# Timing of PSUM evacuation after the up, wo2_p and mup groups of a two-block fp32 transformer kernel, with group names on the accumulator banks

A Trainium2 kernel in Tile, reviewed for correctness before it was run.

## The reference

~~~python
import jax, jax.numpy as jnp
from jax import lax
import numpy as np
D_MODEL = 2048
BATCH = 1
SEQ = 256
DEPTH = 1
HEAD_DIM = 64
N_HEADS_SWA = 16
N_KV_SWA = 2
N_HEADS_FOX = 16
WINDOW = 128
BLOCK = 128
D_FF = 5632
CONV_WIDTH = 3
EPS = 1e-6
D_SWA = N_HEADS_SWA * HEAD_DIM
D_KV_SWA = N_KV_SWA * HEAD_DIM
D_FOX = N_HEADS_FOX * HEAD_DIM
D_MIX = D_SWA + D_FOX
D_IN = D_SWA + 2 * D_KV_SWA + 3 * D_FOX + N_HEADS_FOX
def rmsnorm(x, g):
    xf = x.astype(jnp.float32)
    y = xf * lax.rsqrt(jnp.mean(xf * xf, axis=-1, keepdims=True) + EPS)
    return (y * g.astype(jnp.float32)).astype(x.dtype)
def alibi_slopes(n):
    return jnp.asarray(2.0 ** (-8.0 * np.arange(1, n + 1) / n), dtype=jnp.float32)
def swa_sink_attention(q, k, v, sinks):
    B, S, H, D = q.shape
    KV = k.shape[2]
    G = H // KV
    nB = S // BLOCK
    scale = 1.0 / np.sqrt(D)
    qb = q.reshape(B, nB, BLOCK, KV, G, D)
    def band(t):
        tp = jnp.pad(t, ((0, 0), (BLOCK, 0), (0, 0), (0, 0)))[:, :S]
        return jnp.concatenate([tp.reshape(B, nB, BLOCK, KV, D), t.reshape(B, nB, BLOCK, KV, D)], axis=2)
    kb, vb = band(k), band(v)
    s = jnp.einsum('bnqkgd,bnskd->bnkgqs', qb, kb).astype(jnp.float32) * scale
    q_loc = BLOCK + jnp.arange(BLOCK)
    k_loc = jnp.arange(2 * BLOCK)
    dist = (q_loc[:, None] - k_loc[None, :]).astype(jnp.float32)
    blk_start = jnp.arange(nB) * BLOCK - BLOCK
    k_abs = blk_start[:, None] + k_loc[None, :]
    mask = (dist >= 0)[None] & (dist < WINDOW)[None] & (k_abs >= 0)[:, None, :]
    slopes = alibi_slopes(H).reshape(KV, G)
    s = s - slopes[:, :, None, None] * dist
    s = jnp.where(mask[None, :, None, None], s, -jnp.inf)
    sink = sinks.astype(jnp.float32).reshape(KV, G)[None, None, :, :, None, None]
    m = jnp.maximum(jnp.max(s, axis=-1, keepdims=True), sink)
    p = jnp.exp(s - m)
    p = p / (jnp.sum(p, axis=-1, keepdims=True) + jnp.exp(sink - m))
    o = jnp.einsum('bnkgqs,bnskd->bnqkgd', p.astype(v.dtype), vb)
    return o.reshape(B, S, H, D)
def forgetting_attention(q, k, v, log_f):
    B, S, H, D = q.shape
    nB = S // BLOCK
    scale = 1.0 / np.sqrt(D)
    c = lax.cumsum(log_f, axis=1)
    cT = jnp.transpose(c, (0, 2, 1))
    qb = jnp.moveaxis(q.reshape(B, nB, BLOCK, H, D), 1, 0)
    cb = jnp.moveaxis(cT.reshape(B, H, nB, BLOCK), 2, 0)
    k_pos = jnp.arange(S)
    def one_block(args):
        q_blk, c_blk, n = args
        s = jnp.einsum('bqhd,bshd->bhqs', q_blk, k).astype(jnp.float32) * scale
        s = s + c_blk[..., None] - cT[:, :, None, :]
        q_pos = n * BLOCK + jnp.arange(BLOCK)
        s = jnp.where((q_pos[:, None] >= k_pos[None, :])[None, None], s, -jnp.inf)
        p = jax.nn.softmax(s, axis=-1)
        return jnp.einsum('bhqs,bshd->bqhd', p.astype(v.dtype), v)
    o = lax.map(one_block, (qb, cb, jnp.arange(nB)))
    return jnp.moveaxis(o, 0, 1).reshape(B, S, H, D)
def causal_dwconv(u, w, b):
    S = u.shape[1]
    up = jnp.pad(u, ((0, 0), (CONV_WIDTH - 1, 0), (0, 0)))
    y = b
    for kk in range(CONV_WIDTH):
        y = y + up[:, kk:kk + S] * w[kk]
    return y
def first_inputs(seed: int = 0) -> dict:
    key = jax.random.key(seed)
    ks = jax.random.split(key, 17)
    f32 = jnp.float32
    nrm = lambda k, shape, s: jax.random.normal(k, shape, f32) * s
    gain = lambda k, n: 1.0 + 0.05 * jax.random.normal(k, (DEPTH, n), f32)
    return {
        "x": jax.random.normal(ks[0], (BATCH, SEQ, D_MODEL), f32),
        "pre_mix_g": gain(ks[1], D_MODEL),
        "w_in": nrm(ks[2], (DEPTH, D_MODEL, D_IN), D_MODEL ** -0.5),
        "b_forget": 2.0 + 0.5 * jax.random.normal(ks[3], (DEPTH, N_HEADS_FOX), f32),
        "sinks": nrm(ks[4], (DEPTH, N_HEADS_SWA), 1.0),
        "grp_swa_g": gain(ks[5], D_SWA),
        "grp_fox_g": gain(ks[6], D_FOX),
        "w_out": nrm(ks[7], (DEPTH, D_MIX, D_MODEL), D_MIX ** -0.5),
        "post_mix_g": gain(ks[8], D_MODEL),
        "pre_ffn_g": gain(ks[9], D_MODEL),
        "w_up": nrm(ks[10], (DEPTH, D_MODEL, 2 * D_FF), D_MODEL ** -0.5),
        "conv_w": nrm(ks[11], (DEPTH, CONV_WIDTH, 2 * D_FF), CONV_WIDTH ** -0.5),
        "conv_b": nrm(ks[12], (DEPTH, 2 * D_FF), 0.02),
        "w_down": nrm(ks[13], (DEPTH, D_FF, D_MODEL), D_FF ** -0.5),
        "post_ffn_g": gain(ks[14], D_MODEL),
    }
def first_block(x, pre_mix_g, w_in, b_forget, sinks, grp_swa_g, grp_fox_g, w_out, post_mix_g,
              pre_ffn_g, w_up, conv_w, conv_b, w_down, post_ffn_g):
    B, S, _ = x.shape
    cuts = np.cumsum([D_SWA, D_KV_SWA, D_KV_SWA, D_FOX, D_FOX, D_FOX])
    for l in range(DEPTH):
        h = rmsnorm(x, pre_mix_g[l])
        proj = h @ w_in[l]
        q_a, k_a, v_a, q_b, k_b, v_b, f_b = jnp.split(proj, cuts, axis=-1)
        o_a = swa_sink_attention(q_a.reshape(B, S, N_HEADS_SWA, HEAD_DIM),
                                 k_a.reshape(B, S, N_KV_SWA, HEAD_DIM),
                                 v_a.reshape(B, S, N_KV_SWA, HEAD_DIM), sinks[l])
        log_f = jax.nn.log_sigmoid(f_b.astype(jnp.float32) + b_forget[l].astype(jnp.float32))
        o_b = forgetting_attention(q_b.reshape(B, S, N_HEADS_FOX, HEAD_DIM),
                                   k_b.reshape(B, S, N_HEADS_FOX, HEAD_DIM),
                                   v_b.reshape(B, S, N_HEADS_FOX, HEAD_DIM), log_f)
        o_a = rmsnorm(o_a.reshape(B, S, D_SWA), grp_swa_g[l])
        o_b = rmsnorm(o_b.reshape(B, S, D_FOX), grp_fox_g[l])
        mix = jnp.concatenate([o_a, o_b], axis=-1) @ w_out[l]
        x = x + rmsnorm(mix, post_mix_g[l])
        h = rmsnorm(x, pre_ffn_g[l])
        u = causal_dwconv(h @ w_up[l], conv_w[l], conv_b[l])
        gate, val = jnp.split(u, 2, axis=-1)
        y = (jax.nn.gelu(gate, approximate=True) * val) @ w_down[l]
        x = x + rmsnorm(y, post_ffn_g[l])
    return x
CTX_LEN = 256
GRID_W = 64
N_Q_HEADS = D_MODEL // (2 * HEAD_DIM)
N_KV_HEADS = N_Q_HEADS // 4
ATTN_WIDTH = N_Q_HEADS * HEAD_DIM
KV_WIDTH = N_KV_HEADS * HEAD_DIM
POOL_WINDOWS = (2, 4, 8, 16)
POOL_GROUPS = len(POOL_WINDOWS)
POOL_WIDTH = D_MODEL - ATTN_WIDTH
POOL_GROUP_DIM = POOL_WIDTH // POOL_GROUPS
MIX_WIDTH = ATTN_WIDTH + POOL_WIDTH
IN_WIDTH = ATTN_WIDTH + 2 * KV_WIDTH + POOL_WIDTH
D_FF_2 = 4 * D_MODEL
ROPE_BASE = 10000.0
N_MOD = 6
NEG_INF = -1e30
def rms_norm(x, w):
    xf = x.astype(jnp.float32)
    y = xf * lax.rsqrt(jnp.mean(xf * xf, axis=-1, keepdims=True) + EPS)
    return (y * w.astype(jnp.float32)).astype(x.dtype)
def ada_modulation(cond, w, b):
    m = jax.nn.silu(cond) @ w + b
    return jnp.split(m[..., None, :], N_MOD, axis=-1)
def modulate(h, shift, scale):
    return h * (1.0 + scale) + shift
def split_projection(p):
    B, L, _ = p.shape
    q, k, v, u = jnp.split(p, [ATTN_WIDTH, ATTN_WIDTH + KV_WIDTH, ATTN_WIDTH + 2 * KV_WIDTH], axis=-1)
    return (q.reshape(B, L, N_Q_HEADS, HEAD_DIM), k.reshape(B, L, N_KV_HEADS, HEAD_DIM),
            v.reshape(B, L, N_KV_HEADS, HEAD_DIM), u)
def axial_positions(seq_len):
    rows = seq_len // GRID_W
    row = jnp.broadcast_to(jnp.arange(rows)[:, None], (rows, GRID_W)).reshape(-1)
    col = jnp.broadcast_to(jnp.arange(GRID_W)[None, :], (rows, GRID_W)).reshape(-1)
    return row, col
def rope_2d(x, row, col):
    half = HEAD_DIM // 2
    inv_freq = ROPE_BASE ** (-jnp.arange(0, half, 2, dtype=jnp.float32) / half)
    def rot(xa, pos):
        ang = pos.astype(jnp.float32)[:, None] * inv_freq[None, :]
        cos = jnp.cos(ang)[None, :, None, :]
        sin = jnp.sin(ang)[None, :, None, :]
        x1, x2 = jnp.split(xa, 2, axis=-1)
        return jnp.concatenate([x1 * cos - x2 * sin, x1 * sin + x2 * cos], axis=-1)
    xf = x.astype(jnp.float32)
    out = jnp.concatenate([rot(xf[..., :half], row), rot(xf[..., half:], col)], axis=-1)
    return out.astype(x.dtype)
def latent_window_attention(q, k, v, k_ctx, v_ctx, sink):
    B, L, H, D = q.shape
    G = H // N_KV_HEADS
    nb = L // BLOCK
    scale = HEAD_DIM ** -0.5
    qb = q.reshape(B, nb, BLOCK, N_KV_HEADS, G, D)
    pad = ((0, 0), (BLOCK, BLOCK), (0, 0), (0, 0))
    kp = jnp.pad(k, pad).reshape(B, nb + 2, BLOCK, N_KV_HEADS, D)
    vp = jnp.pad(v, pad).reshape(B, nb + 2, BLOCK, N_KV_HEADS, D)
    kb = jnp.concatenate([kp[:, :-2], kp[:, 1:-1], kp[:, 2:]], axis=2)
    vb = jnp.concatenate([vp[:, :-2], vp[:, 1:-1], vp[:, 2:]], axis=2)
    s_win = jnp.einsum('bnqhgd,bnkhd->bhgnqk', qb, kb).astype(jnp.float32) * scale
    blk = jnp.arange(nb)[:, None, None] * BLOCK
    qpos = blk + jnp.arange(BLOCK)[None, :, None]
    kpos = blk - BLOCK + jnp.arange(3 * BLOCK)[None, None, :]
    valid = (jnp.abs(qpos - kpos) <= WINDOW) & (kpos >= 0) & (kpos < L)
    s_win = jnp.where(valid, s_win, NEG_INF)
    s_ctx = jnp.einsum('bnqhgd,bchd->bhgnqc', qb, k_ctx).astype(jnp.float32) * scale
    s_sink = jnp.broadcast_to(sink.astype(jnp.float32).reshape(N_KV_HEADS, G)[None, :, :, None, None, None],
                              s_win.shape[:-1] + (1,))
    p = jax.nn.softmax(jnp.concatenate([s_win, s_ctx, s_sink], axis=-1), axis=-1)
    n_win = 3 * BLOCK
    n_ctx = k_ctx.shape[1]
    p_win = p[..., :n_win].astype(v.dtype)
    p_ctx = p[..., n_win:n_win + n_ctx].astype(v.dtype)
    out = (jnp.einsum('bhgnqk,bnkhd->bnqhgd', p_win, vb)
           + jnp.einsum('bhgnqc,bchd->bnqhgd', p_ctx, v_ctx))
    return out.reshape(B, L, H * D)
def context_attention(q, k, v, sink):
    B, C, H, D = q.shape
    G = H // N_KV_HEADS
    qg = q.reshape(B, C, N_KV_HEADS, G, D)
    s = jnp.einsum('bqhgd,bkhd->bhgqk', qg, k).astype(jnp.float32) * (HEAD_DIM ** -0.5)
    s_sink = jnp.broadcast_to(sink.astype(jnp.float32).reshape(N_KV_HEADS, G)[None, :, :, None, None],
                              s.shape[:-1] + (1,))
    p = jax.nn.softmax(jnp.concatenate([s, s_sink], axis=-1), axis=-1)[..., :C].astype(v.dtype)
    out = jnp.einsum('bhgqk,bkhd->bqhgd', p, v)
    return out.reshape(B, C, H * D)
def multiscale_pool(u, pool_w, pool_scale):
    B, L, _ = u.shape
    uf = u.astype(jnp.float32)
    csum = jnp.pad(jnp.cumsum(uf, axis=1), ((0, 0), (1, 0), (0, 0)))
    t = jnp.arange(L)
    outs = []
    for g, w in enumerate(POOL_WINDOWS):
        lo = jnp.clip(t - w // 2, 0, L)
        hi = jnp.clip(t - w // 2 + w, 0, L)
        cs = csum[..., g * POOL_GROUP_DIM:(g + 1) * POOL_GROUP_DIM]
        mean = (cs[:, hi] - cs[:, lo]) / (hi - lo).astype(jnp.float32)[None, :, None]
        outs.append(mean - uf[..., g * POOL_GROUP_DIM:(g + 1) * POOL_GROUP_DIM])
    pooled = jnp.stack(outs, axis=2)
    mixed = jnp.einsum('blgc,gcd->blgd', pooled, pool_w.astype(jnp.float32)).reshape(B, L, POOL_WIDTH)
    return (mixed * pool_scale.astype(jnp.float32)).astype(u.dtype)
def squared_relu_mlp(h, w_up, w_down):
    return jnp.square(jax.nn.relu(h @ w_up)) @ w_down
def second_inputs(seed: int = 0) -> dict:
    key = jax.random.key(seed)
    ks = jax.random.split(key, 18)
    f32 = jnp.float32
    nrm = lambda k, shape, s: jax.random.normal(k, shape, f32) * s
    return {
        "x": nrm(ks[0], (BATCH, SEQ, D_MODEL), 1.0),
        "c": nrm(ks[1], (BATCH, D_MODEL), 1.0),
        "ctx": nrm(ks[2], (BATCH, CTX_LEN, D_MODEL), 1.0),
        "c_ctx": nrm(ks[3], (D_MODEL,), 1.0),
        "norm_attn_w": 1.0 + nrm(ks[4], (DEPTH, D_MODEL), 0.02),
        "norm_mlp_w": 1.0 + nrm(ks[5], (DEPTH, D_MODEL), 0.02),
        "w_ada": nrm(ks[6], (DEPTH, D_MODEL, N_MOD * D_MODEL), 0.5 * D_MODEL ** -0.5),
        "b_ada": nrm(ks[7], (DEPTH, N_MOD * D_MODEL), 0.02),
        "w_in": nrm(ks[8], (DEPTH, D_MODEL, IN_WIDTH), D_MODEL ** -0.5),
        "attn_sink": nrm(ks[9], (DEPTH, N_Q_HEADS), 1.0),
        "pool_w": nrm(ks[10], (DEPTH, POOL_GROUPS, POOL_GROUP_DIM, POOL_GROUP_DIM), POOL_GROUP_DIM ** -0.5),
        "pool_scale": 1.0 + nrm(ks[11], (DEPTH, POOL_WIDTH), 0.1),
        "w_out": nrm(ks[12], (DEPTH, MIX_WIDTH, D_MODEL), MIX_WIDTH ** -0.5),
        "w_mlp_up": nrm(ks[13], (DEPTH, D_MODEL, D_FF_2), D_MODEL ** -0.5),
        "w_mlp_down": nrm(ks[14], (DEPTH, D_FF_2, D_MODEL), D_FF_2 ** -0.5),
        "final_norm_w": 1.0 + nrm(ks[15], (D_MODEL,), 0.02),
    }
def second_block(x, c, ctx, c_ctx, norm_attn_w, norm_mlp_w, w_ada, b_ada, w_in, attn_sink,
              pool_w, pool_scale, w_out, w_mlp_up, w_mlp_down, final_norm_w):
    seq_len = x.shape[1]
    row, col = axial_positions(seq_len)
    for layer in range(DEPTH):
        sh_a, sc_a, g_a, sh_m, sc_m, g_m = ada_modulation(c, w_ada[layer], b_ada[layer])
        csh_a, csc_a, cg_a, csh_m, csc_m, cg_m = ada_modulation(c_ctx, w_ada[layer], b_ada[layer])
        h = modulate(rms_norm(x, norm_attn_w[layer]), sh_a, sc_a)
        hc = modulate(rms_norm(ctx, norm_attn_w[layer]), csh_a, csc_a)
        q, k, v, u = split_projection(h @ w_in[layer])
        qc, kc, vc, uc = split_projection(hc @ w_in[layer])
        q = rope_2d(q, row, col)
        k = rope_2d(k, row, col)
        attn = latent_window_attention(q, k, v, kc, vc, attn_sink[layer])
        pool = multiscale_pool(u, pool_w[layer], pool_scale[layer])
        x = x + g_a * (jnp.concatenate([attn, pool], axis=-1) @ w_out[layer])
        hm = modulate(rms_norm(x, norm_mlp_w[layer]), sh_m, sc_m)
        x = x + g_m * squared_relu_mlp(hm, w_mlp_up[layer], w_mlp_down[layer])
        if layer < DEPTH - 1:
            attn_c = context_attention(qc, kc, vc, attn_sink[layer])
            pool_c = multiscale_pool(uc, pool_w[layer], pool_scale[layer])
            ctx = ctx + cg_a * (jnp.concatenate([attn_c, pool_c], axis=-1) @ w_out[layer])
            hcm = modulate(rms_norm(ctx, norm_mlp_w[layer]), csh_m, csc_m)
            ctx = ctx + cg_m * squared_relu_mlp(hcm, w_mlp_up[layer], w_mlp_down[layer])
    return rms_norm(x, final_norm_w)
def setup_inputs(seed=0):
    out = dict(first_inputs(seed))
    for name, value in second_inputs(seed + 1).items():
        if name != "x":
            out[name + "_2"] = value
    return out
def reference(
    x, pre_mix_g, w_in, b_forget, sinks, grp_swa_g, grp_fox_g, w_out, post_mix_g, pre_ffn_g,
    w_up, conv_w, conv_b, w_down, post_ffn_g, c_2, ctx_2, c_ctx_2, norm_attn_w_2, norm_mlp_w_2,
    w_ada_2, b_ada_2, w_in_2, attn_sink_2, pool_w_2, pool_scale_2, w_out_2, w_mlp_up_2,
    w_mlp_down_2, final_norm_w_2,
):
    x = first_block(
        x, pre_mix_g, w_in, b_forget, sinks, grp_swa_g, grp_fox_g, w_out, post_mix_g, pre_ffn_g,
        w_up, conv_w, conv_b, w_down, post_ffn_g,
    )
    return second_block(
        x, c_2, ctx_2, c_ctx_2, norm_attn_w_2, norm_mlp_w_2, w_ada_2, b_ada_2, w_in_2,
        attn_sink_2, pool_w_2, pool_scale_2, w_out_2, w_mlp_up_2, w_mlp_down_2, final_norm_w_2,
    )
_drawn_inputs = setup_inputs
def setup_inputs(seed=0):
    import zlib
    import numpy as np
    out = dict(_drawn_inputs(seed))
    spreads = {}
    factors = {'conv_b': 3.515,
     'ctx_2': 6.005,
     'norm_attn_w_2': 8.0,
     'norm_mlp_w_2': 8.0,
     'b_ada_2': 2.928,
     'attn_sink_2': 8.0,
     'pool_scale_2': 4.858,
     'final_norm_w_2': 2.91}
    for name, (base, spread) in spreads.items():
        noise = np.random.default_rng([zlib.crc32(name.encode()), seed]).standard_normal(out[name].shape)
        drawn = base * np.exp(spread * noise) if base else spread * noise
        out[name] = __import__('jax').numpy.asarray(drawn.astype(out[name].dtype))
    for name, factor in factors.items():
        out[name] = (out[name] * factor).astype(out[name].dtype)
    return out
~~~

## The kernel before

This version deadlocked:

~~~text
DeadlockException: Deadlock detected!
Tile b675_5763 (needed by I-5771, InstMatmult from kernel.py::34) is waiting for a slot of tag 'b' of pool 'ps' (bufs=8); all of that tag's slots are held by b612_5065, b614_5067, b651_5592, b652_5593, b653_5594, b654_5595, b673_5761, b674_5762.
Tile hi678_5783 (needed by I-5785, InstTensorCopy from kernel.py::127) is waiting for a slot of tag 'hi' of pool 'w' (bufs=4); all of that tag's slots are held by hi665_5695, hi666_5713, hi671_5753, hi672_5757.
Tile raw679_5804 (needed by I-5805, InstDMACopy from kernel.py::391) is waiting for a slot of tag 'raw' of pool 'raw' (bufs=4); all of that tag's slots are held by raw664_5693, raw669_5734, raw670_5751, raw677_5780.
If the tiles on a line above must be live at the same time, raise bufs= for their tag or give some of them another tag.
  line 1096, in kernel: with tile.TileContext(nc) as tc:
~~~

Parts that the change does not touch are left out, as marked.

~~~python
import numpy as np
import concourse.bass as bass
import concourse.tile as tile
from concourse import mybir
F32 = mybir.dt.float32
F32R = mybir.dt.float32r
AF = mybir.ActivationFunctionType
ALU = mybir.AluOpType
AX = mybir.AxisListType
D = 2048
T = 256
DFF1 = 5632
DFF2 = 8192
EPS = 1e-6
NEG = -1e30
VEC = {}
_n = 0
for _name, _w in (("pre_mix", 16), ("pre_ffn", 16), ("n_attn", 16), ("n_mlp", 16), ("g_swa", 8), ("g_fox", 8),
                  ("p_scale", 8), ("c", 32), ("b_ada", 96), ("conv", 352)):
    VEC[_name] = (_n, _n + _w)
    _n += _w
NVEC = _n
class Meter:
    def __init__(self, engine, cost):
        self.engine, self.cost, self.work = engine, cost, 0.0
    def __getattr__(self, name):
        f = getattr(self.engine, name)
        def call(*args, **kw):
            out = kw["out"] if "out" in kw else args[0]
            n = 1
            for w in out.shape[1:]:
                n *= w
            self.work += self.cost(name, n, args)
            return f(*args, **kw)
        return call
def pe_cost(name, n, args):
    if name == "transpose":
        return 0.131
    if args[1].dtype == F32R:
        return max(n, 256) / 2400
    k, m = args[1].shape[0], args[1].shape[-1]
    return max(n / 600, 0.11) / (2 if m <= 64 else 1)
def dve_cost(name, n, args):
    return 0.06 + n / (1920 if name in ("tensor_scalar", "tensor_copy") else 960)
class Group:
    def __init__(self, name, nk, width, load, banks, xs, conv=None, before=None, prep=None, after=None, side=None, done=None):
        self.name, self.nk, self.width, self.load, self.banks, self.xs = name, nk, width, load, banks, xs
        self.conv, self.before, self.prep, self.after, self.side, self.done = conv, before, prep, after, side, done
        self.kpc = max(1, 1024 // width)
        self.nb = nk // (2 * self.kpc)
def a_banks(nf, col0=0):
    return [[("A", 256 * j, col0 + 128 * (i + j)) for j in range(min(2, nf - i))] for i in range(0, nf, 2)]
def b_banks(widths, col0=0):
    out = []
    for tt in range(2):
        c = col0
        for n in widths:
            out.append([("B", 0, n, tt, c)])
            c += n
    return out
class Kernel:
    def __init__(self, tc, a, out, es):
        self.tc, self.nc, self.a, self.out = tc, tc.nc, a, out
        self.pe = Meter(tc.nc.tensor, pe_cost)
        self.dve = Meter(tc.nc.vector, dve_cost)
        self.spare = 0.0
        self.fill = None
        P = lambda n, b, **k: es.enter_context(tc.tile_pool(name=n, bufs=b, **k))
        self.ps = P("ps", 8, space=bass.MemoryType.PSUM)
        self.cst = P("cst", 1)
        self.gen = None
        self.raw_p = P("raw", 4)
        self.w_p = P("w", 4)
        self.a8_p = P("a8", 8)
        self.p4_p = P("p4", 9)
        self.row_p = P("row", 1)
        self.p2_p = P("p2", 6)
        self.sm_p = P("sm", 8)
        self.sides = []
        self.n = 0
    def bank(self):
        self.n += 1
        return self.ps.tile([128, 512], F32, tag="b", name=f"b{self.n}")
    def A8(self, shape, dt=F32):
        self.n += 1
        return self.a8_p.tile(shape, dt, tag="a8", name=f"a8_{self.n}")
    def P4(self, shape, dt=F32):
        self.n += 1
        return self.p4_p.tile(shape, dt, tag="p4", name=f"p4_{self.n}")
    def P2(self, w, dt=F32):
        self.n += 1
        return self.p2_p.tile([128, w], dt, tag="p2", name=f"p2_{self.n}")
    def sm(self, w):
        self.n += 1
        return self.sm_p.tile([128, w], F32, tag="sm", name=f"sm_{self.n}")
    def const(self, name, shape, dt=F32):
        return self.cst.tile(shape, dt, tag=name, name=name)
    def vec(self, name, i, n=1):
        o = VEC[name][0] + i
        return self.vecs[:, o:o + n]
    def run(self, groups):
        nc = self.nc
        blocks = [(g, b) for g in groups for b in range(g.nb)]
        raws, ws = {}, {}
        dma_p = [0]
        conv_p = [0]
        def dma_to(i):
            while dma_p[0] <= min(i, len(blocks) - 1):
                g, b = blocks[dma_p[0]]
                self.n += 1
                t = self.raw_p.tile([128, 2080], F32, tag="raw", name=f"raw{self.n}")
                g.load(t[:, :2 * g.kpc * g.width].rearrange("p (k f) -> p k f", f=g.width), b)
                raws[dma_p[0]] = t
                dma_p[0] += 1
        def conv_to(j):
            while conv_p[0] <= min(j, 2 * len(blocks) - 1):
                i, u = divmod(conv_p[0], 2)
                dma_to(i + 2)
                g, b = blocks[i]
                w = g.kpc * g.width
                self.n += 1
                hi = self.w_p.tile([128, 1040], F32R, tag="hi", name=f"hi{self.n}")[:, :w]
                lo = self.w_p.tile([128, 1040], F32R, tag="lo", name=f"lo{self.n}")[:, :w]
                raw = raws[i][:, u * w:(u + 1) * w]
                views = g.conv or (lambda d, r: [(d, r)])
                for h, r in views(hi, raw):
                    nc.scalar.copy(h, r)
                for (l, r), (h, _) in zip(views(lo, raw), views(hi, raw)):
                    self.dve.tensor_tensor(out=l, in0=r, in1=h.bitcast(F32), op=ALU.subtract)
                ws[conv_p[0]] = (hi, lo)
                if u:
                    raws.pop(i)
                conv_p[0] += 1
        banks = None
        for i, (g, b) in enumerate(blocks):
            last = b == g.nb - 1
            conv_to(2 * i + 3)
            if b == 0:
                if g.before:
                    g.before()
                if g.side:
                    self.sides += g.side()
                banks = None
            if g.prep:
                g.prep(b)
            if banks is None:
                banks = [self.bank() for _ in g.banks]
            w2 = [ws.pop(2 * i), ws.pop(2 * i + 1)]
            def unit(bank, prog, u):
                for kk in range(g.kpc):
                    k = (2 * b + u) * g.kpc + kk
                    w = [t[:, kk * g.width:(kk + 1) * g.width] for t in w2[u]]
                    self.products(bank, prog, w, g.xs(k), k == 0, k == g.nk - 1)
            nb = len(banks)
            if not last:
                for u in range(2):
                    if u:
                        conv_to(2 * i + 4)
                    for bank, prog in zip(banks, g.banks):
                        unit(bank, prog, u)
                    self.tick()
                continue
            for n, (bank, prog) in enumerate(zip(banks, g.banks)):
                unit(bank, prog, 0)
                unit(bank, prog, 1)
                if n == (nb - 1) // 2 and nb > 1:
                    self.tick()
                if g.done:
                    g.done(n, bank)
            self.tick()
            if g.after:
                g.after(banks)
    def products(self, bank, prog, w, x, first, last):
        nc = self.nc
        (wh, wl), (xh, xl) = w, x
        for n, op in enumerate(prog):
            passes = ((wh, xh), (wh, xl), (wl, xh))
            for m, (ww, xx) in enumerate(passes):
                if op[0] == "A":
                    _, o, c = op
                    dst, lhsT, rhs = bank[:, o:o + 256], ww[:, c:c + 128], xx
                else:
                    _, o, w_, tt, c = op
                    dst, lhsT, rhs = bank[:, o:o + w_], xx[:, 128 * tt:128 * tt + 128], ww[:, c:c + w_]
                self.pe.matmul(dst, lhsT, rhs, start=first and n == 0 and m == 0,
                                 stop=last and n == len(prog) - 1 and m == 2, skip_group_check=True)
    def tick(self):
        for s in list(self.sides):
            if next(s, "end") == "end":
                self.sides.remove(s)
        spare = 0.95 * self.pe.work - self.dve.work
        self.spare = min(self.spare + spare - getattr(self, "last_spare", spare), 4.0)
        self.last_spare = spare
        while self.fill and self.spare >= 1.3:
            before = self.dve.work
            if next(self.fill, "end") == "end":
                self.fill = None
            self.spare -= self.dve.work - before
            self.last_spare -= self.dve.work - before
    def later(self, *steps, every=1):
        def gen():
            for f in steps:
                for _ in range(every):
                    yield
                f()
# ... lines 206 to 217 left out
    def make_ht(self, src, gain, shift=None):
        nc = self.nc
        his = [self.A8([128, 8, 256], F32R) for _ in range(2)]
        los = [self.A8([128, 8, 256], F32R) for _ in range(2)]
        done = [0]
        def emit(i):
            bk = self.bank()
# ... lines 225 to 229 left out
            if shift is None:
                for f in range(2):
# ... lines 232 to 234 left out
                    self.dve.scalar_tensor_tensor(out=l[:, f], in0=p, scalar=g, in1=h[:, f].bitcast(F32),
                                                   op0=ALU.mult, op1=ALU.subtract)
            else:
                t = self.P2(512)
                for f in range(2):
# ... lines 240 to 246 left out
        def need(n):
            while done[0] < min(n, 8):
                emit(done[0])
                done[0] += 1
        def xs(k):
            return his[k // 8][:, k % 8], los[k // 8][:, k % 8]
# ... lines 253 to 266 left out
    def scale_rows(self, x, ss, n=D, out=None):
        nc = self.nc
        r = self.rstd(ss, n)
        o = x if out is None else out
        nc.scalar.activation(o[:, 1024:], x[:, 1024:], AF.Copy, scale=r)
        self.dve.tensor_scalar(out=o[:, :1024], in0=x[:, :1024], scalar1=r, scalar2=None, op0=ALU.mult)
# ... lines 273 to 278 left out
    def attn1(self, jobs, v_of, evac, bias, sink):
        nc = self.nc
        n = len(jobs)
        S, Z, DEN, PT = {}, {}, {}, {}
# ... lines 283 to 294 left out
        def soft(i):
# ... lines 296 to 299 left out
            if sink:
# ... lines 301 to 303 left out
                r0, r1 = slice(0, 129), slice(129, 386)
            else:
                for o, w, tt in ((0, 128, 0), (128, 256, 1)):
                    self.dve.scalar_tensor_tensor(out=z[:, 1 + o:1 + o + w], in0=s[:, o:o + w],
# ... lines 308 to 329 left out
        def pv(i):
            o = self.bank()
            for kt in range(2):
                for e in (i - 1, i):
                    half, h = jobs[e][2], jobs[e][3]
                    p = slice(64 * half, 64 * half + 64)
                    if kt == 0:
                        self.pe.matmul(o[p, 0:256], v_of(h, 0), PT[e][:, 0:256], start=True, stop=False,
                                         skip_group_check=True)
                    else:
                        self.pe.matmul(o[p, 128:256], v_of(h, 1), PT[e][:, 256:384], start=False, stop=True,
                                         skip_group_check=True)
# ... lines 342 to 356 left out
    def o_evac(self, his, los, gain, acc, base=0):
        nc = self.nc
        def evac(i, o):
# ... lines 360 to 364 left out
            if k == 0:
                nc.scalar.activation(acc, o[:, 0:256], AF.Square)
            else:
                sq = self.P2(512)
                nc.scalar.activation(sq[:, :256], o[:, 0:256], AF.Square)
                nc.gpsimd.tensor_tensor(out=acc, in0=acc, in1=sq[:, :256], op=ALU.add)
        return evac
    def token_rstd(self, acc, n):
# ... lines 373 to 378 left out
        s = self.cst.tile([128, 4], F32, tag=f"tr{self.n}", name=f"tr{self.n}")
# ... lines 380 to 382 left out
    def ada_side(self):
        order = [t for s in (1, 0, 2, 4, 3, 5) for t in range(16 * s, 16 * s + 16)]
        raw = {}
        def dma(e):
            if e < len(order):
                self.n += 1
                t = self.raw_p.tile([128, 2080], F32, tag="raw", name=f"raw{self.n}")
# ... lines 390 to 415 left out
    def row_of(self, cols, tile_=None):
        nc = self.nc
        t = tile_ if tile_ is not None else self.A8([128, D])
        for c in range(4):
            bk = self.bank()
# ... lines 421 to 424 left out
            if c % 2:
                self.dve.tensor_copy(out=t[:, 512 * c:512 * c + 512], in_=bk)
            else:
                nc.scalar.copy(t[:, 512 * c:512 * c + 512], bk)
        return t
    def main(self):
# ... lines 431 to 477 left out
        for v in range(2):
            t = self.row_p.tile([128, D], F32, tag=f"srow{v}", name=f"srow{v}")
# ... lines 480 to 483 left out
        def v_after(banks):
# ... lines 485 to 489 left out
            for tt in range(2):
                for c, w in enumerate((352, 352, 320)):
                    dst, src = vb[tt][:, 352 * c:352 * c + w], banks[3 * tt + c][:, 0:w]
                    if (tt + c) % 2:
                        self.dve.tensor_copy(out=dst, in_=src)
                    else:
                        ac.copy(dst, src)
            self.sides.append(decay(f))
# ... lines 498 to 531 left out
        groups = [Group("v", 16, 1040, self.loader(w_in, 0, 3328, 1040), b_banks((352, 352, 336)), xs,
                        before=v_before, prep=x_prep, after=v_after)]
        def kva_after(banks):
            st["kva"] = kva = self.P4([128, 1024])
# ... lines 536 to 544 left out
            self.sides.append(turn())
        groups.append(Group("kva", 16, 256, self.loader(w_in, 0, 1024, 256), a_banks(2), xs, after=kva_after))
        def copy_out(dsts, banks):
            for i, (d, b) in enumerate(zip(dsts, banks)):
                if i % 2:
                    self.dve.tensor_copy(out=d, in_=b)
                else:
                    ac.copy(d, b)
        def pairs(tiles):
# ... lines 554 to 557 left out
        def qa_conv(d, r):
            return [(d.rearrange("p (j s d) -> p s j d", s=2, d=64), r.rearrange("p (s j d) -> p s j d", s=2, d=64))]
        groups.append(Group("qa", 16, 1024, self.loader(w_in, 0, 0, 1024), a_banks(8), xs, conv=qa_conv, after=qa_after))
        def swa():
            st["oa"] = hi, lo = [self.A8([128, 8, 256], F32R) for _ in range(2)]
# ... lines 563 to 581 left out
        def qk_group(part):
            def load(t, b):
                load_halves(t, w_in[256 * b:256 * b + 256, 1280:3328], 512 * part)
            def after(banks):
                st["qk", part] = qk = [self.P4([128, 4, 256]) for _ in range(2)]
                copy_out(pairs(qk), banks)
            return Group(f"qk{part}", 16, 1024, load, a_banks(8), xs, after=after, side=swa if part == 0 else lambda: fox(0))
        groups += [qk_group(0), qk_group(1)]
        w_out = a["w_out"]
# ... lines 591 to 597 left out
        def wo_a(half):
# ... lines 599 to 601 left out
            def before():
                st["ra"] = self.token_rstd(st["acc_a"], 1024)
                st["m"] = [self.A8([128, D]) for _ in range(2)]
            def after(banks):
                for tt in range(2):
                    for c in range(2):
# ... lines 608 to 610 left out
            return Group(f"wo_a{half}", 8, 1024, load, b_banks((512, 512)),
                         lambda k: (st["oa"][0][:, k], st["oa"][1][:, k]),
                         before=before if half == 0 else None, after=after, side=(lambda: fox(1)) if half == 0 else None)
        def wo_b(half):
            def before():
# ... lines 616 to 622 left out
                st["ss"] = self.sm(8)
            def done(n, bank):
                tt, c = divmod(n, 2)
                cols = slice(1024 * half + 512 * c, 1024 * half + 512 * c + 512)
                m = st["m"][tt][:, cols]
                self.dve.scalar_tensor_tensor(out=m, in0=bank, scalar=st["rb"][:, tt:tt + 1], in1=m,
                                              op0=ALU.mult, op1=ALU.add)
                i = 4 * tt + 2 * half + c
                self.square_sum(m, st["ss"][:, i:i + 1])
                self.dve.tensor_tensor(out=m, in0=m, in1=st["row"](cols), op=ALU.mult)
            return Group(f"wo_b{half}", 8, 1024, self.loader(w_out, 1024, 1024 * half, 1024), b_banks((512, 512)),
                         lambda k: (st["ob"][0][:, k], st["ob"][1][:, k]), before=before if half == 0 else None, done=done)
        groups += [wo_a(0), wo_a(1), wo_b(0), wo_b(1)]
        def residual(y, x, ss):
            s2 = self.sm(8)
            for tt in range(2):
                r = self.rstd(ss[:, 4 * tt:4 * tt + 4], D)
                for c in range(4):
                    cols = slice(512 * c, 512 * c + 512)
                    self.dve.scalar_tensor_tensor(out=x[tt][:, cols], in0=y[tt][:, cols], scalar=r, in1=x[tt][:, cols],
                                                   op0=ALU.mult, op1=ALU.add)
                    self.square_sum(x[tt][:, cols], s2[:, 4 * tt + c:4 * tt + c + 1])
            return s2
        ht = {}
        def up_before():
            s2 = residual(st["m"], st["x"], st["ss"])
            for tt in range(2):
                self.scale_rows(st["x"][tt], s2[:, 4 * tt:4 * tt + 4], out=st["m"][tt])
            m = st["m"]
            ht["need"], ht["xs"] = self.make_ht(lambda tt, k: m[tt][:, 128 * k:128 * k + 128], self.vec("pre_ffn", 0, 16))
        gs = {}
        def up(g):
            def load(t, b):
                load_halves(t, a["w_up"][256 * b:256 * b + 256], 512 * g)
            def after(banks):
                cw = lambda t, f: self.vecs[:, VEC["conv"][0] + 4 * t + f:VEC["conv"][0] + 4 * t + f + 1]
                gs[g] = out = [None, None]
                gv = []
                def taps(s, i):
                    if not gv:
                        gv.extend(self.P4([128, 4, 256]) for _ in range(2))
                    t = 44 * s + 4 * g + i
                    p = banks[2 * s + i // 2][:, 256 * (i % 2):256 * (i % 2) + 256]
                    d = gv[s][:, i]
                    ac.activation(d, p, AF.Identity, scale=cw(t, 2), bias=cw(t, 3))
                    self.dve.scalar_tensor_tensor(out=d[:, 1:256], in0=p[:, 0:255], scalar=cw(t, 1), in1=d[:, 1:256],
                                                  op0=ALU.mult, op1=ALU.add)
                    self.dve.scalar_tensor_tensor(out=d[:, 2:256], in0=p[:, 0:254], scalar=cw(t, 0), in1=d[:, 2:256],
                                                  op0=ALU.mult, op1=ALU.add)
                def act(i):
                    gate, val = gv[0][:, i:i + 2], gv[1][:, i:i + 2]
                    ac.activation(gate, gate, AF.Gelu_apprx_tanh)
                    self.dve.tensor_tensor(out=val, in0=gate, in1=val, op=ALU.mult)
                def split(i):
                    if i == 0:
                        out[:] = [self.P4([128, 4, 256], F32R) for _ in range(2)]
                    val, hi, lo = gv[1][:, i:i + 2], out[0][:, i:i + 2], out[1][:, i:i + 2]
                    ac.copy(hi, val)
                    self.dve.tensor_tensor(out=lo, in0=val, in1=hi.bitcast(F32), op=ALU.subtract)
                steps = []
                for i in (0, 2):
                    steps += [lambda s=s, j=j: taps(s, j) for j in (i, i + 1) for s in range(2)]
                    steps += [lambda i=i: act(i), lambda i=i: split(i)]
                self.later(*steps)
            return Group(f"up{g}", 16, 1024, load, a_banks(8), lambda k: ht["xs"](k),
                         before=up_before if g == 0 else None, prep=(lambda b: ht["need"](b + 3)) if g == 0 else None,
                         after=after)
        def accumulate(y, bank, n, half, first):
            tt, c = divmod(n, 2)
            d = y[tt][:, 1024 * half + 512 * c:1024 * half + 512 * c + 512]
            if first:
                ac.copy(d, bank)
            else:
                self.dve.tensor_tensor(out=d, in0=bank, in1=d, op=ALU.add)
        def down(us, half, w, per, xk, first, last, extra=None):
            k0 = 128 * per * us[0]
            def before():
                if first and half == 0:
                    st["y"] = [self.A8([128, D]) for _ in range(2)]
                if last and half == 0:
                    st["row"] = self.row(a["post_ffn_g"])
                    st["ss"] = self.sm(8)
            def done(n, bank):
                if last:
                    accumulate(st["y"], bank, n, half, first)
                    last(n, half)
            def after(banks):
                if not last:
                    self.later(*[lambda n=n: accumulate(st["y"], banks[n], n, half, first) for n in range(4)])
                if extra:
                    extra(half)
            return Group(f"dn{us[0]}{half}", per * len(us), 1024, self.loader(w, k0, 1024 * half, 1024), b_banks((512, 512)),
                         xk, before=before, done=done, after=after)
        def last1(n, half):
            tt, c = divmod(n, 2)
            cols = slice(1024 * half + 512 * c, 1024 * half + 512 * c + 512)
            i = 4 * tt + 2 * half + c
            y = st["y"][tt][:, cols]
            self.square_sum(y, st["ss"][:, i:i + 1])
            self.dve.tensor_tensor(out=y, in0=y, in1=st["row"](cols), op=ALU.mult)
        def dn1(us, first=False, last=None, extra=None):
            xk = lambda k: (gs[us[k // 4]][0][:, k % 4], gs[us[k // 4]][1][:, k % 4])
            return [down(us, half, a["w_down"], 4, xk, first, last, extra) for half in range(2)]
        def ctx_prep(half):
            if not half:
                return
            ct = [[self.P4([128, 1024]) for _ in range(2)] for _ in range(2)]
            ss = self.sm(8)
            for tt in range(2):
                for h in range(2):
                    sy.dma_start(out=ct[tt][h], in_=a["ctx"][128 * tt:128 * tt + 128, 1024 * h:1024 * h + 1024])
                for c in range(4):
                    self.square_sum(ct[tt][c // 2][:, 512 * (c % 2):512 * (c % 2) + 512], ss[:, 4 * tt + c:4 * tt + c + 1])
                r = self.rstd(ss[:, 4 * tt:4 * tt + 4], D)
                ac.activation(ct[tt][0], ct[tt][0], AF.Copy, scale=r)
                self.dve.tensor_scalar(out=ct[tt][1], in0=ct[tt][1], scalar1=r, scalar2=None, op0=ALU.mult)
            st["ct"] = ct
# ... lines 740 to 744 left out
        for i in range(2, 11, 2):
            groups.append(up(i))
            groups += dn1((i - 2, i - 1), first=i == 2, extra=ctx_prep if i == 10 else None)
            if i + 1 < 11:
                groups.append(up(i + 1))
# ... lines 750 to 761 left out
        groups.append(Group("ckv", 16, 512, self.loader(w_in2, 0, 1024, 512), kv_banks, lambda k: ht["c_xs"](k),
                            before=ctx_before, prep=lambda b: ht["c_need"](2 * b + 4), after=ckv_after))
        def h2_before():
            s2 = residual(st["y"], st["x"], st["ss"])
# ... lines 766 to 795 left out
        groups.append(Group("kv", 16, 512, self.loader(w_in2, 0, 1024, 512), kv_banks, lambda k: ht["xs"](k),
                            before=h2_before, prep=lambda b: ht["need"](2 * b + 4), after=kv_after))
        def u_after(banks):
            st["u"] = u = [self.P4([128, 1024]) for _ in range(2)]
# ... lines 800 to 806 left out
        groups.append(Group("u", 16, 1024, self.loader(w_in2, 0, 1536, 1024), b_banks((512, 512)), lambda k: ht["xs"](k),
                            before=u_before, after=u_after))
        def pool_side():
            u, band, pw = st["u"], st["band"], st["pw"]
# ... lines 811 to 838 left out
        def q_after(banks):
            st["qr"] = qr = [self.P2(512) for _ in range(4)]
            for i in range(4):
                if i % 2:
                    self.dve.tensor_copy(out=qr[i][:, :512], in_=banks[i])
                else:
                    ac.copy(qr[i][:, :512], banks[i])
        def q_conv(d, r):
            return [(d[:, 512 * h:512 * h + 512].rearrange("p (i s d) -> p s i d", s=2, d=64),
                     r[:, 512 * h:512 * h + 512].rearrange("p (s i d) -> p s i d", s=2, d=64)) for h in range(2)]
        groups.append(Group("q", 16, 1024, self.loader(w_in2, 0, 0, 1024), a_banks(8), lambda k: ht["xs"](k),
                            conv=q_conv, after=q_after, side=lambda: [pool_side()]))
        def attn2():
            q = [self.P4([128, 4, 256]) for _ in range(2)]
# ... lines 853 to 861 left out
            S, Z, DEN, PT, O = {}, {}, {}, {}, {}
# ... lines 863 to 891 left out
                pt = self.P2(516)
                ac.copy(pt[:, :512], bk)
                PT[e] = pt
            def pv(e):
                i, qt, _ = jobs[e]
                if qt == 0:
                    O[i] = self.bank()
                o = O[i]
                for kt in range(4):
                    for x in (e - 1, e):
                        s = jobs[x][2]
                        src, r = (kv, kt) if kt < 2 else (ckv, kt - 2)
                        g = 2 * (i // 4) + s
                        self.pe.matmul(o[64 * s:64 * s + 64, 128 * qt:128 * qt + 128],
                                         src[:, 512 + 256 * r + 64 * g:576 + 256 * r + 64 * g],
                                         PT[x][:, 128 * kt:128 * kt + 128], start=kt == 0, stop=kt == 3,
                                         skip_group_check=True)
                PT.pop(e - 1)
                PT.pop(e)
                if qt:
                    ac.copy(hi[:, i], o[:, 0:256])
                    self.dve.tensor_tensor(out=lo[:, i], in0=o[:, 0:256], in1=hi[:, i].bitcast(F32), op=ALU.subtract)
                    O.pop(i)
            for e in range(n + 3):
                if e < n:
                    qk(e)
                if 0 <= e - 2 < n:
                    trans(e - 2)
                if 0 <= e - 3 < n and (e - 3) % 2:
                    pv(e - 3)
                if e < n:
                    soft(e)
                if 0 <= e - 1 < n:
                    norm(e - 1)
                if e % 2:
                    yield
        w_out2 = a["w_out_2"]
        def gated(n, bank, half, row, sums=None):
            x = st["x"]
            tt, c = divmod(n, 2)
            cols = slice(1024 * half + 512 * c, 1024 * half + 512 * c + 512)
            t = self.P2(512)
            self.dve.tensor_tensor(out=t[:, :512], in0=bank, in1=row[:, cols], op=ALU.mult)
            self.dve.tensor_tensor(out=x[tt][:, cols], in0=x[tt][:, cols], in1=t[:, :512], op=ALU.add)
            if sums is not None:
                i = 4 * tt + 2 * half + c
                self.square_sum(x[tt][:, cols], sums[:, i:i + 1])
        def wo2_p(half):
            def before():
                self.ada_need((2,))
                st["ga"] = self.row_of(self.ada[:, 32:48])
            return Group(f"wo2_p{half}", 8, 1024, self.loader(w_out2, 1024, 1024 * half, 1024), b_banks((512, 512)),
                         lambda k: (st["pool"][0][:, k], st["pool"][1][:, k]), before=before if half == 0 else None,
                         after=lambda banks: self.later(*[lambda n=n: gated(n, banks[n], half, st["ga"]) for n in range(4)]), side=(lambda: [attn2()]) if half == 0 else None)
        def wo2_a(half):
            def load(t, b):
                hh, j = b // 2, 2 * (b % 2)
                load_pairs(t, pair_rows(w_out2, 512 * hh, 4, 1024 * half)(j, 2))
            def before():
                for s in list(self.sides):
                    self.drain(s)
                st["ss"] = self.sm(8)
            return Group(f"wo2_a{half}", 8, 1024, load, b_banks((512, 512)),
                         lambda k: (st["at"][0][:, k], st["at"][1][:, k]), before=before if half == 0 else None,
                         done=lambda n, bank: gated(n, bank, half, st["ga"], st["ss"]))
        groups += [wo2_p(0), wo2_p(1), wo2_a(0), wo2_a(1)]
        def up2_before():
            self.ada_need((3, 4))
            xs_ = [self.A8([128, D]) for _ in range(2)]
            for tt in range(2):
                self.scale_rows(st["x"][tt], st["ss"][:, 4 * tt:4 * tt + 4], out=xs_[tt])
            ht["need"], ht["xs"] = self.make_ht(lambda tt, k: xs_[tt][:, 128 * k:128 * k + 128],
                                                gain_of("n_mlp", self.ada[:, 64:80], "gain_m"), self.ada[:, 48:64])
        def up2(g):
            def after(banks):
                gs[g] = hi, lo = [], []
                def split(i):
                    if i % 2 == 0:
                        hi.append(self.P4([128, 4, 256], F32R))
                        lo.append(self.P4([128, 4, 256], F32R))
                    t = self.P2(512)
                    t2 = t[:, :512].rearrange("p (j t) -> p j t", j=2)
                    h, l = [x[i // 2][:, 2 * (i % 2):2 * (i % 2) + 2] for x in (hi, lo)]
                    ac.activation(t[:, :512], banks[i], AF.Relu)
                    self.dve.scalar_tensor_tensor(out=t[:, :512], in0=banks[i], scalar=0.0, in1=t[:, :512],
                                                  op0=ALU.max, op1=ALU.mult)
                    ac.copy(h, t2)
                    self.dve.tensor_tensor(out=l, in0=t2, in1=h.bitcast(F32), op=ALU.subtract)
                self.later(*[lambda i=i: split(i) for i in range(4)], every=2)
            return Group(f"mup{g}", 16, 1024, self.loader(a["w_mlp_up"], 0, 1024 * g, 1024), a_banks(8),
                         lambda k: ht["xs"](k), before=up2_before if g == 0 else None,
                         prep=(lambda b: ht["need"](b + 3)) if g == 0 else None, after=after)
        def dn2(u):
            xk = lambda k: (gs[u][0][k // 4][:, k % 4], gs[u][1][k // 4][:, k % 4])
            k0 = 1024 * u
            def after(half):
                def fold(tt):
                    y = st["y"][tt][:, 1024 * half:1024 * half + 1024]
                    x = st["x"][tt][:, 1024 * half:1024 * half + 1024]
                    self.dve.tensor_tensor(out=y, in0=y, in1=st["gm"][:, 1024 * half:1024 * half + 1024], op=ALU.mult)
                    self.dve.tensor_tensor(out=x, in0=x, in1=y, op=ALU.add)
                def f(banks):
                    if u == 0 and half == 0:
                        st["y"] = [self.A8([128, D]) for _ in range(2)]
                    if u < 7:
                        steps = [lambda n=n: accumulate(st["y"], banks[n], n, half, u == 0) for n in range(4)]
                        if u == 6:
                            steps += [lambda: fold(0), lambda: fold(1)]
                        self.later(*steps)
                return f
            def done(half):
                def f(n, bank):
                    if u == 7:
                        gated(n, bank, half, st["gm"], st["ss"])
                return f
            def before():
                if u == 6:
                    self.ada_need((5,))
                    st["gm"] = self.row_of(self.ada[:, 80:96])
                if u == 7:
                    st["row"] = self.row(a["final_norm_w"])
                    st["ss"] = self.sm(8)
            return [Group(f"mdn{u}{half}", 8, 1024, self.loader(a["w_mlp_down"], k0, 1024 * half, 1024), b_banks((512, 512)),
                          xk, before=before if half == 0 else None, after=after(half), done=done(half)) for half in range(2)]
        groups += [up2(0)]
        for g in range(1, 8):
            groups.append(up2(g))
            groups += dn2(g - 1)
        groups += dn2(7)
        self.run(groups)
        for tt in range(2):
            r = self.rstd(st["ss"][:, 4 * tt:4 * tt + 4], D)
            for c in range(2):
                cols = slice(1024 * c, 1024 * c + 1024)
                x = st["x"][tt][:, cols]
                self.dve.scalar_tensor_tensor(out=x, in0=x, scalar=r, in1=st["row"](cols), op0=ALU.mult, op1=ALU.mult)
                sy.dma_start(out=self.out[128 * tt:128 * tt + 128, cols], in_=x)
def body(tc, a, out):
    from contextlib import ExitStack
    with ExitStack() as es:
        k = Kernel(tc, a, out, es)
        with tc.manual_schedule():
            k.main()
def arrays(inp):
# ... lines 1036 to 1067 left out
    for m in range(128):
        if m % 32 < 16:
            perm[m + 16, m] = -1
        else:
            perm[m - 16, m] = 1
    out["perm"] = perm
# ... lines 1074 to 1088 left out
def kernel(**inputs):
# ... lines 1090 to 1093 left out
    a = {n: nc.dram_tensor(f"in_{n}", v.shape, F32, kind="ExternalInput").ap() for n, v in arr.items()}
    out = nc.dram_tensor("out", (T, D), F32, kind="ExternalOutput").ap()
    with tile.TileContext(nc) as tc:
        body(tc, a, out)
    r = run_bass_kernel_spmd(nc, [{f"in_{n}": v for n, v in arr.items()}], core_ids=[0])
    return r.results[0]["out"].reshape(1, T, D)
~~~

## The change

The kernel streams weight groups through eight shared PSUM banks and defers part of the evacuation work into ticks of the following group. The change frees banks sooner. The conv taps of an `up` group now run two per tick, all ahead of the gelu and split steps. `wo2_p` applies its gated residual as each bank finishes, and the `mup` splits run on every tick rather than every second one. Banks also carry their group's name, so slot reports are easier to read.

~~~diff
--- before.py
+++ after.py
@@ -77,11 +77,11 @@
         self.p2_p = P("p2", 6)
         self.sm_p = P("sm", 8)
         self.sides = []
         self.n = 0
-    def bank(self):
+    def bank(self, tag="aux"):
         self.n += 1
-        return self.ps.tile([128, 512], F32, tag="b", name=f"b{self.n}")
+        return self.ps.tile([128, 512], F32, tag="b", name=f"b{self.n}_{tag}")
     def A8(self, shape, dt=F32):
         self.n += 1
         return self.a8_p.tile(shape, dt, tag="a8", name=f"a8_{self.n}")
     def P4(self, shape, dt=F32):
@@ -143,9 +143,9 @@
                 banks = None
             if g.prep:
                 g.prep(b)
             if banks is None:
-                banks = [self.bank() for _ in g.banks]
+                banks = [self.bank(g.name) for _ in g.banks]
             w2 = [ws.pop(2 * i), ws.pop(2 * i + 1)]
             def unit(bank, prog, u):
                 for kk in range(g.kpc):
                     k = (2 * b + u) * g.kpc + kk
@@ -678,13 +678,10 @@
                         out[:] = [self.P4([128, 4, 256], F32R) for _ in range(2)]
                     val, hi, lo = gv[1][:, i:i + 2], out[0][:, i:i + 2], out[1][:, i:i + 2]
                     ac.copy(hi, val)
                     self.dve.tensor_tensor(out=lo, in0=val, in1=hi.bitcast(F32), op=ALU.subtract)
-                steps = []
-                for i in (0, 2):
-                    steps += [lambda s=s, j=j: taps(s, j) for j in (i, i + 1) for s in range(2)]
-                    steps += [lambda i=i: act(i), lambda i=i: split(i)]
-                self.later(*steps)
+                self.later(*[lambda i=i: (taps(0, i), taps(1, i)) for i in range(4)],
+                           *[lambda f=f, i=i: f(i) for i in (0, 2) for f in (act, split)])
             return Group(f"up{g}", 16, 1024, load, a_banks(8), lambda k: ht["xs"](k),
                          before=up_before if g == 0 else None, prep=(lambda b: ht["need"](b + 3)) if g == 0 else None,
                          after=after)
         def accumulate(y, bank, n, half, first):
@@ -941,9 +938,9 @@
                 self.ada_need((2,))
                 st["ga"] = self.row_of(self.ada[:, 32:48])
             return Group(f"wo2_p{half}", 8, 1024, self.loader(w_out2, 1024, 1024 * half, 1024), b_banks((512, 512)),
                          lambda k: (st["pool"][0][:, k], st["pool"][1][:, k]), before=before if half == 0 else None,
-                         after=lambda banks: self.later(*[lambda n=n: gated(n, banks[n], half, st["ga"]) for n in range(4)]), side=(lambda: [attn2()]) if half == 0 else None)
+                         done=lambda n, bank: gated(n, bank, half, st["ga"]), side=(lambda: [attn2()]) if half == 0 else None)
         def wo2_a(half):
             def load(t, b):
                 hh, j = b // 2, 2 * (b % 2)
                 load_pairs(t, pair_rows(w_out2, 512 * hh, 4, 1024 * half)(j, 2))
@@ -976,9 +973,9 @@
                     self.dve.scalar_tensor_tensor(out=t[:, :512], in0=banks[i], scalar=0.0, in1=t[:, :512],
                                                   op0=ALU.max, op1=ALU.mult)
                     ac.copy(h, t2)
                     self.dve.tensor_tensor(out=l, in0=t2, in1=h.bitcast(F32), op=ALU.subtract)
-                self.later(*[lambda i=i: split(i) for i in range(4)], every=2)
+                self.later(*[lambda i=i: split(i) for i in range(4)])
             return Group(f"mup{g}", 16, 1024, self.loader(a["w_mlp_up"], 0, 1024 * g, 1024), a_banks(8),
                          lambda k: ht["xs"](k), before=up2_before if g == 0 else None,
                          prep=(lambda b: ht["need"](b + 3)) if g == 0 else None, after=after)
         def dn2(u):
~~~

## The check

The check is the build for the chip, then a run in the instruction-level simulator with its race detector on. The run must end, and the outputs must be finite and agree with the reference within bounds. The ways it can end:

A. it passes
B. a data race: two accesses to the same memory (SBUF, PSUM or DRAM) that nothing orders, a PSUM bank conflict among them
C. a semaphore race: a wait that different increments can meet, or an increment or clear that is not ordered with a wait and can change what the wait sees
D. deadlock or hang: instructions wait on each other for ever, whether the build finds the cycle, the simulator stops, or the run times out
E. NaN or inf turns up in an output or on the way
F. wrong values: finite, but they differ from the reference by more than the check allows
G. a read of memory that was never written or still holds another tile's data, or an access out of bounds
H. the build refuses the kernel: no space, an operand or instruction that the hardware rules do not allow, or a check of the builder such as low-precision accumulation
I. the chip stops the program with an error

## The review, before the run

**What bounds the banks.** `P("ps", 8, ...)` takes the whole of PSUM: the Trainium skill's PSUM page gives 8 banks of 2 KiB per partition, and each tile is `[128, 512]` fp32. `a_banks(8)` and `b_banks((512, 512))` give four banks each, so two adjacent groups fill the pool. With engines following code order, no slot cycle can arise if the live count in code order never exceeds 8.

**Ticks.** A four-block group ticks 8 times: 3 blocks × 2, plus 2 in the last block. An eight-block group ticks 16 times. The end of `later` is not shown. If the generator is not primed, step k runs at tick k+2; if it is primed, one tick earlier. The later case is used below.

**Old failure.** b612 and b614 fit `banks[1]` and `banks[3]` of an `up` group, which only `taps` with i = 2, 3 release. Of 12 steps, 7 ran in the 8 ticks of the first `dn` half. So 2 + 4 + 4 = 10 banks were wanted. ACT stood at hi678, in front of the remaining taps.

**`up` to `dn`.** The steps are now four tap pairs, then `act(0)`, `split(0)`, `act(2)`, `split(2)`. The taps end at tick 5 of the first `dn` half, so the second half finds 4 + 4 = 8. `split(2)` falls on tick 9, in the second half. Its output is read only by a later `dn` pair, or by the dn for unit 10 after dn(8,9). `act(i)` still follows the taps of i and i+1, the lambdas bind `f` and `i` by default, and `out` is still allocated in `split(0)`.

**`dn` halves.** `accumulate` empties the banks at ticks 2–5 of the next group, so the total stays 8. A four-k `dn` for unit 10 has only 4 ticks. One bank may then carry into its second half, where the first tick takes it before any `done`. Its own banks are emptied in `done`, so the count is 1 + 4.

**`wo2_p` with attn2.** `done` releases all four banks inside the group, so `wo2_p1` starts with no predecessor banks. attn2 holds at most S[e], the transpose bank and O[i], giving 4 + 3 = 7. The old form would have wanted 11. `st["ga"]` is built in `before` of half 0, and nothing else writes `x` meanwhile. `wo2_a` still drains the sides before reading `st["at"]`.

**P2, 6 slots.** At an attn2 yield about four are live (two Z if Z is a P2 tile, two PT), and `gated` adds one transient. Inside `trans` the count peaks at five. This rests partly on omitted lines.

**`mup` to `mdn`.** Splits now run at ticks 2–5; with `every=2` the fourth fell on tick 9, after the next half began. `mdn6` calls `row_of` before its own banks exist, so mup7's 4 banks plus one auxiliary make 5. Then 4 + 4 = 8. `fold` for half 1 ends at tick 7 of `mdn70`, before `mdn71` gates those columns.

**P4, 9 slots.** dn phase: two earlier units (4) + `gv` (2) + `out` (2) = 8. mup phase: 4 + 4 = 8. `ctx_prep`: 4 + unit 10 (2) + possibly a row (2) = 8.

**A8, 8 slots.** x, y and four hi/lo tiles make 8. `gm` comes after mup7's last use of its hi/lo tiles.

**raw, hi, lo.** The prefetch depth is untouched: three block raws plus one ada raw, and four hi/lo pairs.

**Numerics and flags.** The arithmetic, `start` conditions and operand layouts are unchanged. Each bank's first matmul clears its bits and the second program writes disjoint columns, as the PSUM page requires. `wo2_p` still adds the same products to `x`.

**Least trust.** The attn2 stretch under `wo2_p`, and everything else after the first `dn` pair. The old build probably stopped there, so later slot pressure is untested, and parts of `pool_side`, `attn2` and `ada_side` are not shown. The visible counts leave one spare bank.

A 0.76, B 0.02, C 0.01, D 0.11, E 0.01, F 0.04, G 0.02, H 0.02, I 0.01

Forecast: A

## The result

The version passed the check.

## Why

**What stopped the earlier build.** Name numbers come from `self.n`, so they rise in code order, and a four-bank group takes four in a row. The held banks b612 and b614 are two of 611–614. In the old `up` steps, taps for i = 0, 1 read `banks[0]` and `banks[2]`, and taps for i = 2, 3 read the other two. That alternating pattern fits b612 and b614. Then come b651–b654 (first `dn` half) and b673–b676 (second half).

In code order the second half's first block runs as follows:

1. `conv_to(2 * i + 3)` creates hi671 and hi672; hi665 and hi666 were created in the first half's last two blocks, so all four `hi` slots are taken.
2. The u = 0 matmuls run on b673 to b676.
3. A tick runs.
4. `conv_to(2 * i + 4)` creates hi678.
5. Later ticks run the remaining taps.

PE stood at b675 with 2 + 4 + 2 banks taken. ACT stood at hi678, which needs the slot of hi665, and that slot waits for the u = 0 matmuls. The last taps on b612 and b614 follow hi678 on ACT. That closes the cycle.

**`up` to `dn`.** An eight-k half ticks 3 × 2 + 2 = 8 times. If the generator made by `later` is not primed, step k runs at tick k + 2. The line `*[lambda i=i: (taps(0, i), taps(1, i)) for i in range(4)]` therefore ends at tick 5, and the second half finds 4 + 4 = 8 banks. The pairing keeps the count at 8 with a margin of ticks. Eight single taps placed first would end at tick 9, after the second half's four banks are first written, and would want 1 + 4 + 4 = 9 (not run). That is a shortage and not by itself a cycle: tick 9 stands before `conv_to(2 * i + 4)` in code order, so ACT might still reach the last tap. Paired taps in the old order would end at tick 7 and fit the count (not run).

**Order inside the deferred steps.** `act` and `split` still follow the taps they read. `split(2)` falls on tick 9, in the second half. That is harmless for banks, because it touches only `gv` and `out`. The lambdas bind `i=i` and `f=f`; without these, every step would use the last value.

**`mup` to `mdn`.** Without `every=2` the four splits run at ticks 2–5. With it, step k runs at tick 2k + 3, so the fourth lands on tick 9: 1 + 4 + 4 = 9. If `later` is primed, that tick becomes 8 and the count fits. As with the single taps, a ninth place wanted at tick 9 need not close a cycle. No separate run of the old form is shown.

**`wo2_p`.** `done=lambda n, bank: gated(n, bank, half, st["ga"])` reads each bank inside its own group, so half 1 starts with none of half 0's banks held. With the review's three attn2 banks that gives 7, where deferral would give 11 (not run). `x` receives the same gated products from both halves, still before those of `wo2_a`.

**Values.** No matmul flag, layout or formula changed; evacuation steps moved to other positions, and the bank tiles got longer names. The passing run confirms that the dependencies follow the new positions.

**Not settled.** The run does not show which of the three timing changes is necessary on its own. The printed code leaves open whether `later` is primed, and the bank use of `ada_side`, `pool_side` and part of `attn2` is not visible.

## On a chip

The pass says nothing about time: nothing shown measures whether paired taps or immediate `wo2_p` evacuation stall PE. The Trainium skill's ScalarE page reports that activation tables are approximations with a separate error budget per function; the margin of the gelu results is not shown. No chip run is shown.

## The review in hindsight

The forecast was right. The deciding step was reading b612 and b614 as `banks[1]` and `banks[3]` of an `up` group, then counting ticks: "7 ran in the 8 ticks of the first `dn` half", against taps that now "end at tick 5". It applied the same tick count to `mup` and a bank count to `wo2_p`. It also took the later of the two possible starts for `later`, which is the safe choice since the end of that function is left out.

One statement is wrong. "The visible counts leave one spare bank" holds only for the attn2 stretch, with 7. The review's own counts for the `dn` and `mdn` halves are 4 + 4 = 8, with no spare: one auxiliary bank first written among the second half's opening matmuls would fill a ninth place.

The account of the old cycle was also short. It named ACT standing at hi678, but did not say that hi678 waits for hi665, which PE's u = 0 matmuls must release. That link turns a shortage into a cycle.

## What to carry to other kernels

When evacuation of a shared pool is deferred into ticks of a later group, count the ticks available before the next group first writes its tiles, and place the last read of each tile on that line. Count steps per tile, since a bank read by two steps is freed only by the second. When a deadlock report names several waiters, order them by code position: here the first was a plain shortage, and the second showed why the releasing work could not be reached.
